# A change to a kernel

A Trainium2 kernel in Tile. Each change is traced through the code before it is run; then its result is given, and at the end why.

## The inputs

From the reference program:

~~~python
D_MODEL = 1024
BATCH = 1
SEQ = 1024
DEPTH = 2
GRID_W = 64
CTX_LEN = 256
HEAD_DIM = 64
ROPE_THETA = 10000.0
EPS = 1e-6
ATTN_SCALE = HEAD_DIM ** -0.5
Q_BLOCK = 128
ATT_WIDTH = D_MODEL // 2
ATT_HEADS = ATT_WIDTH // HEAD_DIM
ATT_KV_HEADS = ATT_HEADS // 4
ATT_GROUP = ATT_HEADS // ATT_KV_HEADS
ATT_KV_WIDTH = ATT_KV_HEADS * HEAD_DIM
POOL_WINDOWS = (2, 4, 8, 16)
POOL_WIDTH = D_MODEL // 4
POOL_GROUP_DIM = POOL_WIDTH // len(POOL_WINDOWS)
NA_WIDTH = D_MODEL // 4
NA_HEADS = NA_WIDTH // HEAD_DIM
NA_KH_MAX = 8
NA_KW = 16
MIX_WIDTH = ATT_WIDTH + POOL_WIDTH + NA_WIDTH
IN_SPLITS = (ATT_WIDTH, ATT_KV_WIDTH, ATT_KV_WIDTH, ATT_WIDTH,
             POOL_WIDTH, POOL_WIDTH,
             NA_WIDTH, NA_WIDTH, NA_WIDTH, NA_WIDTH)
IN_OFFSETS = tuple(int(o) for o in np.cumsum((0,) + IN_SPLITS))
IN_WIDTH = IN_OFFSETS[-1]
SPLIT_POINTS = IN_OFFSETS[1:-1]
kernel_name = "hybrid_parallel_heads_diffusion_block"
_drawn_inputs = setup_inputs
def setup_inputs(seed: int = 0) -> dict:
    key = jax.random.key(seed)
    ks = jax.random.split(key, 16)
    f32 = jnp.float32
    n = lambda k, shape: jax.random.normal(k, shape, f32)
    return {
        "x": n(ks[0], (BATCH, SEQ, D_MODEL)),
        "c": n(ks[1], (BATCH, D_MODEL)),
        "ctx": n(ks[2], (BATCH, CTX_LEN, D_MODEL)),
        "c_ctx": n(ks[3], (D_MODEL,)),
        "norm_gain": 1.0 + 0.02 * n(ks[4], (DEPTH, D_MODEL)),
        "w_mod": 0.5 * D_MODEL ** -0.5 * n(ks[5], (DEPTH, D_MODEL, 3 * D_MODEL)),
        "b_mod": 0.02 * n(ks[6], (DEPTH, 3 * D_MODEL)),
        "w_in": D_MODEL ** -0.5 * n(ks[7], (DEPTH, D_MODEL, IN_WIDTH)),
        "att_q_gain": 1.0 + 0.02 * n(ks[8], (DEPTH, HEAD_DIM)),
        "att_k_gain": 1.0 + 0.02 * n(ks[9], (DEPTH, HEAD_DIM)),
        "pool_w": POOL_GROUP_DIM ** -0.5 * n(ks[10], (DEPTH, len(POOL_WINDOWS), POOL_GROUP_DIM, POOL_GROUP_DIM)),
        "pool_scale": 1.0 + 0.02 * n(ks[11], (DEPTH, POOL_WIDTH)),
        "na_q_gain": 1.0 + 0.02 * n(ks[12], (DEPTH, HEAD_DIM)),
        "na_k_gain": 1.0 + 0.02 * n(ks[13], (DEPTH, HEAD_DIM)),
        "na_rpb": 0.1 * n(ks[14], (DEPTH, NA_HEADS, 2 * NA_KH_MAX - 1, 2 * NA_KW - 1)),
        "w_out": MIX_WIDTH ** -0.5 * n(ks[15], (DEPTH, MIX_WIDTH, D_MODEL)),
    }
def setup_inputs(seed=0):
    import zlib
    import numpy as np
    out = dict(_drawn_inputs(seed))
    spreads = {}
    factors = {'ctx': 5.203,
     'norm_gain': 8.0,
     'b_mod': 4.77,
     'att_q_gain': 8.0,
     'att_k_gain': 8.0,
     'pool_scale': 8.0,
     'na_q_gain': 8.0,
     'na_k_gain': 8.0,
     'na_rpb': 28.187}
    for name, (base, spread) in spreads.items():
        noise = np.random.default_rng([zlib.crc32(name.encode()), seed]).standard_normal(out[name].shape)
        drawn = base * np.exp(spread * noise) if base else spread * noise
        out[name] = __import__('jax').numpy.asarray(drawn.astype(out[name].dtype))
    for name, factor in factors.items():
        out[name] = (out[name] * factor).astype(out[name].dtype)
    return out
~~~

## The kernel

This version passes the check below. Parts that the changes do not touch are left out, as marked.

~~~python
from contextlib import ExitStack
import concourse.bass as bass
import concourse.tile as tile
from concourse import mybir
from concourse._compat import with_exitstack
F32 = mybir.dt.float32
F32R = mybir.dt.float32r
BF16 = mybir.dt.bfloat16
AF = mybir.ActivationFunctionType
ALU = mybir.AluOpType
AX = mybir.AxisListType
PSUM = bass.MemoryType.PSUM
DRAM = bass.MemoryType.DRAM
P = 128
D = 1024
SEQ = 1024
CTX = 256
NT = SEQ + CTX
DEPTH = 2
KT = D // P
NTL = SEQ // P
NTT = NT // P
HD = 64
EPS = 1e-6
NEG = -1e30
PB = 7
QB = 7
GA_SHIFTS = [[(), (0, 1), (2, 3), ()], [(4, 5), (6, 7), (8, 9), ()], [(10, 11), (12, 13), (14, 15), ()], [(16, 17), (18, 19), (), ()], [(), (), (), ()]]
C_AQ, C_AK, C_AG, C_BZ, C_NQ, C_NV, C_NG = 0, 512, 768, 1280, 1792, 2304, 2560
POOL_W = (2, 4, 8, 16)
RPB_PAD = 64
RPB_H = 15 * 31
RPB_S = 2 * RPB_PAD + DEPTH * 4 * RPB_H
def na_keys(j):
    if j < 2:
        return 0, 4, 6 - 2 * j
    if j < 6:
        return j - 2, 5, None
    return 4, 4, 14 - 2 * j
# ... lines 40 to 42 left out
    def __init__(self):
        self.q = []
    def later(self, k, fn):
        self.q.append((k, fn))
    def tick(self):
        due = [fn for k, fn in self.q if k <= 0]
        self.q = [(k - 1, fn) for k, fn in self.q if k > 0]
        for fn in due:
            fn()
    def flush(self):
        while self.q:
            self.tick()
# ... lines 55 to 62 left out
):
    nc = tc.nc
    PE, ACT, DVE, POOL, SP = nc.tensor, nc.scalar, nc.vector, nc.gpsimd, nc.sync
    def pool(name, bufs=1, space=None, side=None):
        kw = {}
        if space is not None:
            kw["space"] = space
        if space is not DRAM:
            kw["reuse_waits"] = "tile"
        if side is not None:
            kw["side"] = side
        return tc.tile_pool(name=name, bufs=bufs, **kw)
# ... lines 75 to 80 left out
    ps_b = [pss.tile([P, 512], F32, name=f"ps_b{i}") for i in range(3)]
    ps_c = pss.tile([P, 512], F32, name="ps_c")
# ... lines 83 to 85 left out
    def use_banks(kind):
        wide.px.close()
        wp_ = wide.px.enter_context(pool(f"psw{wide.b}_{wide.n}", 1, PSUM))
        n, w = (4, 512) if kind == "one" else (2, 1024)
        wide.t = [wp_.tile([P, w], F32, name=f"ps_w{i}") for i in range(n)]
    def ps_wide(name):
        wide.n += 1
        return wide.t[wide.n % len(wide.t)]
    ps_pair = ps_bank = ps_wide
    def ps_one(name):
        wide.b += 1
        return ps_b[wide.b % 3]
    def ps_acc(name):
        return ps_c
    def dt_(shape, name, dt=F32):
        return dram.tile(shape, dt, name=name)
# ... lines 102 to 112 left out
    ident = const.tile([P, P], F32, name="ident")
    SP.dma_start(out=ident, in_=k_ident)
    ones = const.tile([P, 64], F32, name="ones")
    DVE.memset(ones, 1.0)
    onec = const.tile([P, 1], F32, name="onec")
    DVE.memset(onec, 1.0)
    cmask = const.tile([P, 64], F32, name="cmask")
    SP.dma_start(out=cmask, in_=k_mask)
    edge = const.tile([P, 2, 16], F32, name="edge")
    gcol = const.tile([P, 4, DEPTH], F32, name="gcol")
    def load_gains():
        for i, g in enumerate((na_k_gain, att_k_gain, att_q_gain, na_q_gain)):
            for hf in range(2):
                SP.dma_start(out=gcol[hf * 64:(hf + 1) * 64, i, :], in_=g.rearrange("l d -> d l"))
        DVE.tensor_scalar(out=gcol[:, 2:4], in0=gcol[:, 2:4], scalar1=0.125, scalar2=None, op0=ALU.mult)
        SP.dma_start(out=edge, in_=k_edge)
    hh = const.tile([P, KT, NT], F32R, name="hh")
    hl = const.tile([P, KT, NT], F32R, name="hl")
    cvec = const.tile([P, KT, 2], F32, name="cvec")
    acol = const.tile([P, DEPTH, 2, KT], F32, name="acol")
    bcol = const.tile([P, DEPTH, 2, KT], F32, name="bcol")
    nbcol = const.tile([P, DEPTH, 2, KT], F32, name="nbcol")
    def rsqrt(v, n, tag):
        t = small.tile([P, n], F32, tag=tag + "t", name="rs_t")
        y = small.tile([P, n], F32, tag=tag + "y", name="rs_y")
        a = small.tile([P, n], F32, tag=tag + "a", name="rs_a")
        ACT.activation(out=t, in_=v, func=AF.Ln)
        ACT.activation(out=y, in_=t, func=AF.Exp, scale=-0.5)
        DVE.tensor_tensor(out=a, in0=y, in1=y, op=ALU.mult)
        DVE.scalar_tensor_tensor(out=a, in0=a, scalar=-0.5, in1=v, op0=ALU.mult, op1=ALU.mult)
        DVE.scalar_tensor_tensor(out=y, in0=a, scalar=1.5, in1=y, op0=ALU.add, op1=ALU.mult)
        return y
    def sigmoid(dst, src):
        ACT.activation(out=dst, in_=src, func=AF.Exp, scale=-1.0)
        ACT.activation(out=dst, in_=dst, func=AF.Ln, bias=onec)
        ACT.activation(out=dst, in_=dst, func=AF.Exp, scale=-1.0)
    def mod_part(l, c0, wpool, wbufs):
        st = _Env()
        def step(k):
            if k == 0:
                st.b = wpool.tile([P, 256], F32, name="bmod")
# ... lines 154 to 157 left out
            t = wpool.tile([P, D], F32, name="wmod", bufs=wbufs)
# ... lines 159 to 162 left out
            if k == KT - 1:
                m = wpool.tile([P, 256], F32, name="msb")
# ... lines 165 to 169 left out
    def mod_cols(l):
        g = small.tile([P, KT], F32, tag="gcol", name="gcol")
        SP.dma_start(out=g, in_=norm_gain[l].rearrange("(k p) -> p k", p=P))
        for v in range(2):
            SP.dma_start(out=bcol[:, l, v, :], in_=modd[l][v, 0:D].rearrange("(k p) -> p k", p=P))
            s = small.tile([P, KT], F32, tag="scol", name="scol")
            SP.dma_start(out=s, in_=modd[l][v, D:2 * D].rearrange("(k p) -> p k", p=P))
            DVE.scalar_tensor_tensor(out=acol[:, l, v, :], in0=s, scalar=1.0, in1=g, op0=ALU.add, op1=ALU.mult)
            DVE.tensor_scalar(out=nbcol[:, l, v, :], in0=bcol[:, l, v, :], scalar1=-1.0, scalar2=None, op0=ALU.mult)
    def rows3(t):
        return t.rearrange("p (k c) -> p k c", c=P)
    def h_norm(xts, hp, keep):
        n = len(xts)
        ss = small.tile([P, 4], F32, tag="lnss", name="lnss")
        outs = []
        for i, xt in enumerate(xts):
            if keep:
                o = rows3(hp.tile([P, D], F32, name="xn", bufs=4))
# ... lines 188 to 192 left out
        vv = small.tile([P, 4], F32, tag="lnv", name="lnv")
# ... lines 194 to 198 left out
    def h_steps(l, t0, xns, hp, tname="htmp"):
# ... lines 200 to 202 left out
        def step(k):
            ps = ps_one("ps_ht")
            for i in range(n):
                PE.transpose(ps[:, i * P:(i + 1) * P], xns[i][:, k, :], ident)
            a, b, nb = acol[:, l, v, k:k + 1], bcol[:, l, v, k:k + 1], nbcol[:, l, v, k:k + 1]
            dst = hh[:, k, t0 * P:t0 * P + w]
            ACT.activation(out=dst, in_=ps[:, :w], func=AF.Identity, scale=a, bias=b)
            tmp = hp.tile([P, 512], F32, name=tname, bufs=2)
            POOL.tensor_scalar(out=tmp[:, :w], in0=dst.bitcast(F32), scalar1=1.0, scalar2=nb, op0=ALU.mult, op1=ALU.add)
            DVE.scalar_tensor_tensor(out=hl[:, k, t0 * P:t0 * P + w], in0=ps[:, :w], scalar=a, in1=tmp[:, :w],
                                     op0=ALU.mult, op1=ALU.subtract)
        return [lambda k=k: step(k) for k in range(KT)]
    def x_rows(t):
        return x[0, t * P:(t + 1) * P, :] if t < NTL else ctx_in[0, (t - NTL) * P:(t - NTL + 1) * P, :]
    def split_w(pair, raw, cols):
        ACT.activation(out=pair[0][:, cols], in_=raw, func=AF.Copy)
        DVE.tensor_tensor(out=pair[1][:, cols], in0=raw, in1=pair[0][:, cols].bitcast(F32), op=ALU.subtract)
    CHUNKS = ((0, 4), (4, 4), (8, 2))
# ... lines 221 to 227 left out
    vrow = pm.tile([40, P], F32, name="vrow")
# ... lines 229 to 231 left out
    sel = pm.tile([P, 2], F32, name="sel")
    SP.dma_start(out=sel, in_=k_sel)
    def mod_load(j):
        blk = stg.tile([P, KT, 256], F32, name="wmod", bufs=4)
        for i in range(2):
            SP.dma_start(out=blk[:, :, i * P:(i + 1) * P],
                         in_=w_mod[0, :, i * D + j * P:i * D + (j + 1) * P].rearrange("(k p) c -> p k c", p=P))
        return blk
    def mod_rows(blk):
        ps = ps_acc("ps_mod")
        for k in range(KT):
            g = k % 4 * 32
            PE.matmul(ps[g:g + 32, 0:256], csel[:, k, :], blk[:, k, :], start=(k < 4), stop=(k >= 4))
        m = pm.tile([P, 256], F32, name="mrows", bufs=2)
        ACT.activation(out=m, in_=ps[:, 0:256], func=AF.Copy)
        return m
    def mod_set(j, m):
        ps = ps_one("ps_sel")
        for i in range(2):
            PE.matmul(ps[:, 2 * i:2 * i + 2], m[:, i * P:(i + 1) * P], sel, start=True, stop=True)
        DVE.tensor_scalar(out=acol[:, 0, :, j], in0=ps[:, 2:4], scalar1=vcol[:, 32 + j:33 + j], scalar2=vcol[:, 16 + j:17 + j],
                          op0=ALU.add, op1=ALU.mult)
        DVE.tensor_scalar(out=bcol[:, 0, :, j], in0=ps[:, 0:2], scalar1=vcol[:, 24 + j:25 + j], scalar2=None, op0=ALU.add)
        DVE.tensor_scalar(out=nbcol[:, 0, :, j], in0=bcol[:, 0, :, j], scalar1=-1.0, scalar2=None, op0=ALU.mult)
    def load_x(t0, n, tiles):
        for i, xt in enumerate(tiles):
            SP.dma_start(out=xt, in_=rows3(x_rows(t0 + i)))
        return tiles
    blocks = [mod_load(0)]
    x0 = load_x(0, 4, [rows3(pm.tile([P, D], F32, name="xt", bufs=8)) for _ in range(4)])
    ps = ps_one("ps_v")
    PE.transpose(ps[:, 0:40], vrow, ident[0:40, 0:40])
    vcol = pm.tile([P, 40], F32, name="vcol")
    DVE.tensor_copy(vcol, ps[:, 0:40])
    DVE.tensor_scalar(out=vcol[:, 32:40], in0=vcol[:, 32:40], scalar1=1.0, scalar2=None, op0=ALU.add)
    csig = pm.tile([P, 16], F32, name="csig")
# ... lines 268 to 270 left out
    csel = pm.tile([P, KT, 32], F32, name="csel")
# ... lines 272 to 274 left out
    def emit_bias(kz):
        z = kz.tile([64, RPB_PAD], F32, name="rpbz")
        DVE.memset(z, 0.0)
        SP.dma_start(out=rpbd[:, 0:RPB_PAD], in_=z)
        SP.dma_start(out=rpbd[:, RPB_S - RPB_PAD:], in_=z)
        SP.dma_start(out=rpbd[:, RPB_PAD:RPB_S - RPB_PAD],
                     in_=na_rpb.rearrange("l h a b -> (l h a b)").unsqueeze(0).to_broadcast([64, DEPTH * 4 * RPB_H]))
    def head(src, h, kind, cols):
        return src[h // 2, kind, h % 2 * 64:(h % 2 + 1) * 64, cols]
    def load_parts(t, src, h, cols, top=0):
        for kind in range(2):
            i = kind ^ top
            SP.dma_start(out=t[i * 64:(i + 1) * 64].bitcast(F32), in_=head(src, h, kind, cols))
    for l in range(DEPTH):
        last = l == DEPTH - 1
        ntq = NTL if last else NTT
        chunks = ((0, 512), (512, 512)) if last else ((0, 512), (512, 512), (1024, 256))
        lag = _Lag()
        env = _Env()
# ... lines 294 to 297 left out
        def fill(n=1):
            for _ in range(n):
                if todo:
                    todo.pop(0)()
        def load_w_tile(cols, k):
            wh = wp.tile([P, 512], F32R, name="wh", bufs=9)
            wl = wp.tile([P, 512], F32R, name="wl", bufs=9)
            raw = wp.tile([P, 512], F32, name="wraw", bufs=4)
            o = 0
            for c0, w in cols:
                SP.dma_start(out=raw[:, o:o + w], in_=w_in[l, k * P:(k + 1) * P, c0:c0 + w])
                o += w
            split_w((wh, wl), raw[:, :o], slice(0, o))
            return wh, wl
        def load_w(cols):
            return [load_w_tile(cols, k) for k in range(KT)]
        def proj_tok(W, t, n, off=0):
            ps = ps_bank("ps_tok")
            ts_ = slice(t * P, (t + 1) * P)
            for k in range(KT):
                wh, wl = W[k]
                a, b = hh[:, k, ts_], hl[:, k, ts_]
                PE.matmul(ps[:, :n], a, wh[:, off:off + n], start=(k == 0), stop=False)
                PE.matmul(ps[:, :n], a, wl[:, off:off + n], start=False, stop=False)
                PE.matmul(ps[:, :n], b, wh[:, off:off + n], start=False, stop=(k == KT - 1))
            return ps
        def feat_step(ps, W, k, f, t0, n):
            wh, wl = W[k]
            fs, ts_ = slice(f * P, (f + 1) * P), slice(t0, t0 + n)
            PE.matmul(ps[:, :n], wh[:, fs], hh[:, k, ts_], start=(k == 0), stop=False)
            PE.matmul(ps[:, :n], wh[:, fs], hl[:, k, ts_], start=False, stop=False)
            PE.matmul(ps[:, :n], wl[:, fs], hh[:, k, ts_], start=False, stop=(k == KT - 1))
        def proj_feat(W, f, t0, n, bank=None):
            ps = (bank or ps_bank)("ps_feat")
            for k in range(KT):
                feat_step(ps, W, k, f, t0, n)
            return ps
        def silu_to(dst, ps, n):
            s = wp.tile([P, 512], F32, name="sig", bufs=2)
            sigmoid(s[:, :n], ps)
            DVE.tensor_tensor(out=dst, in0=ps, in1=s[:, :n], op=ALU.mult)
        ntok = SEQ if last else NT
        L = ntok + (24 if last else 32)
        streams = [(0, 8, SEQ)] + ([] if last else [(SEQ, 24 + SEQ, CTX)])
        def pool_mix(f):
            z = zt[:, f]
            sa = pb.tile([P, NT + 32], F32, name="sa", tag="sa")
            sb = pb.tile([P, NT + 32], F32, name="sb", tag="sb")
            pl = pb.tile([P, NT], F32, name="pl")
# ... lines 347 to 361 left out
        def pool_out(f, pl):
            wbd = pb.tile([P, P], F32, name="wbd", bufs=2)
# ... lines 364 to 366 left out
            psc = pb.tile([P, 1], F32, name="psc", bufs=2)
# ... lines 368 to 374 left out
        def pool_in(f, t0, n, ps):
            if f < 2:
                o = t0 + (8 if t0 < SEQ else 24)
                ACT.activation(out=zt[:, f, o:o + n], in_=ps[:, :n], func=AF.Copy)
            else:
                silu_to(ub[:, f - 2, t0:t0 + n], ps[:, :n], n)
        W = load_w([(C_BZ, 512)]) if l else []
        if not l:
            banks = [ps_bank("ps_feat") for _ in range(4)]
            rows = None
            x1 = [rows3(pm.tile([P, D], F32, name="xt", bufs=8)) for _ in range(4)]
            for j in range(KT + 4):
# ... lines 387 to 393 left out
                if j == KT - 1:
                    load_gains()
                    x2 = load_x(NTL, 2, [rows3(pm.tile([P, D], F32, name="xt", bufs=8)) for _ in range(2)])
# ... lines 397 to 410 left out
        nv = lp.tile([P, NTT, 256], F32, name="nv")
        av = lp.tile([P, NTT, 128], F32, name="av")
# ... lines 413 to 415 left out
        zt = pb.tile([P, 2, NT + 32], F32, name="zt")
        ub = pb.tile([P, 2, NT], F32, name="ub")
        DVE.memset(zt[:, :, 0:8], 0.0)
        DVE.memset(zt[:, :, 8 + SEQ:24 + SEQ], 0.0)
        if not last:
            DVE.memset(zt[:, :, 24 + NT:32 + NT], 0.0)
        if not l:
            for f in range(4):
                pool_in(f, 0, 512, banks[f])
            fill(2)
        for t0, n in chunks[1 - last:]:
            for f in range(4):
                pool_in(f, t0, n, proj_feat(W, f, t0, n))
# ... lines 429 to 440 left out
        W = load_w([(C_NG, 256)])
        for t in range(ntq):
            ps = proj_tok(W, t, 256)
            g = wp.tile([P, 512], F32, name="gate", bufs=2)
# ... lines 445 to 452 left out
        W = load_w([(C_AK, 256), (C_NV, 256)])
        ipx = ExitStack()
        def open_ip():
            env.ip = ipx.enter_context(pool(f"ip{l}"))
            ip = env.ip
            cs, sn = [ip.tile([P, NTL, 64], F32, name=n) for n in ("cos", "sin")]
# ... lines 459 to 461 left out
            for nm, gain in (("k", att_k_gain), ("q", att_q_gain)):
                g = ip.tile([P, 64], F32, name="g" + nm)
# ... lines 464 to 466 left out
                ct = ip.tile([P, NTL, 64], F32, name="ct" + nm)
                st = ip.tile([P, NTL, 64], F32, name="st" + nm)
# ... lines 469 to 478 left out
        def qk_norm(ps, nh, t, rope):
            ip = env.ip
            w = nh * 64
            sq = ip.tile([P, 512], F32, name="sq", bufs=2)
            ACT.activation(out=sq[:, :w], in_=ps, func=AF.Square)
            ss = small.tile([P, 8], F32, tag="qss", name="qss")
            DVE.reduce_sum(out=ss[:, :nh], in_=sq[:, :w].rearrange("p (h d) -> p h d", d=64), axis=AX.X)
            v = small.tile([P, 8], F32, tag="qv", name="qv")
            DVE.tensor_scalar(out=v[:, :nh], in0=ss[:, :nh], scalar1=1.0 / HD, scalar2=EPS, op0=ALU.mult, op1=ALU.add)
            y = rsqrt(v[:, :nh], nh, "qk")
            xn = ip.tile([P, 512], F32, name="qkn", bufs=3)
# ... lines 490 to 495 left out
            r = ip.tile([P, 512], F32, name="qkr", bufs=3)
            r2 = ip.tile([P, 512], F32, name="qkr2", bufs=1)
# ... lines 498 to 509 left out
        def qk_store(xr, np_, t, gain, dst):
# ... lines 511 to 513 left out
            hi = env.ip.tile([P, 4, P], F32R, name="qkhi", bufs=3)
            lo = env.ip.tile([P, 4, P], F32R, name="qklo", bufs=3)
# ... lines 516 to 535 left out
        W = load_w([(C_AQ, 512)])
# ... lines 537 to 543 left out
        W = load_w([(C_NQ, 512)])
# ... lines 545 to 556 left out
        W = load_w([(C_AG, 512)])
        gates = []
        def gate_tok(t):
            ps = proj_tok(W, t, 512)
            g = wp.tile([P, 512], F32, name="gate", bufs=2)
            silu_to(g, ps, 512)
            SP.dma_start(out=agc[t - NTL], in_=g)
        def gate_feat(f, t0, n):
            ps = proj_feat(W, f, t0, n, ps_one if f == 3 else None)
            g = wp.tile([P, 512], F32, name="gate", bufs=2)
            silu_to(g, ps, 512)
            SP.dma_start(out=agd[f, :, t0:t0 + n], in_=g)
# ... lines 569 to 579 left out
        tab_bufs = [(ak_.tile([P, 14, 64], F32, name=f"ntab{i}"), ak_.tile([P, 10, 64], F32, name=f"itab{i}")) for i in range(2)]
        def kst():
            return ak_.tile([P, NT], F32R, name="kst", bufs=6)
        def load_high(src, h):
            k1 = kst()
            for i in range(2):
                SP.dma_start(out=k1[i * 64:(i + 1) * 64].bitcast(F32), in_=head(src, h, 1, slice(0, NT)))
            return k1
        def load_gk(g):
            k1, k2 = load_high(kad, g), kst()
            SP.dma_start(out=k2[64:128].bitcast(F32), in_=head(kad, g, 0, slice(0, NT)))
            POOL.memset(k2[0:64].bitcast(F32), 0.0)
            POOL.memset(k2[0:1].bitcast(F32), 1.0)
            return k1, k2
        def na_table(h):
            T, I = tab_bufs[h % 2]
            for qr in range(2):
                off = RPB_PAD + (l * 4 + h) * RPB_H + (1 - qr) * 31 + 15
                SP.dma_start(out=T[qr * 64:(qr + 1) * 64],
                             in_=bass.AP(rpbd.tensor, rpbd.offset + off, [[RPB_S - 1, 64], [31, 14], [1, 64]]))
            POOL.tensor_tensor(out=T, in0=T, in1=cmask.unsqueeze(1).to_broadcast([P, 14, 64]), op=ALU.add)
        def na_inner(h):
            T, I = tab_bufs[h % 2]
            POOL.tensor_copy(I, T[:, 2:12])
            POOL.memset(I[0:64, 8:10], NEG)
            POOL.memset(I[64:128, 0:1], NEG)
            POOL.memset(I[64:128, 9:10], NEG)
        def load_nq(h, c0, n):
            t = ak_.tile([P, 512], F32R, name="nq", tag="q", bufs=QB)
            load_parts(t[:, :n], qnd, h, slice(c0, c0 + n), 1 - h % 2)
            return t
        cur = {}
        def na_keys_load(pr):
            heads = (2 * pr, 2 * pr + 1)
            k1 = [load_high(knd, h) for h in heads]
            k2 = kst()
            SP.dma_start(out=k2.bitcast(F32), in_=knd[pr, 0])
            cur["k", pr] = [(k1[hi], k2[hi * 64:(hi + 1) * 64]) for hi in range(2)]
        def na_tables(pr):
            for h in range(2):
                na_table(2 * pr + h)
        def na_inners(pr):
            for h in range(2):
                na_inner(h)
        def na_q(pr, cc):
            cur["q", pr, cc] = [load_nq(2 * pr + hi, cc * 512, 512 if cc < 2 else 256) for hi in range(2)]
# ... lines 626 to 631 left out
        def store_u(f, t0, n, u, eng=DVE):
            dst = hh[:, f, t0:t0 + n]
            ACT.activation(out=dst, in_=u, func=AF.Copy)
            eng.tensor_tensor(out=hl[:, f, t0:t0 + n], in0=u, in1=dst.bitcast(F32), op=ALU.subtract)
        def pool_u(f, t0, n):
            u = ap_.tile([P, 512], F32, name="fin", tag="fin", bufs=4)
            SP.dma_start(out=u[:, :n], in_=upd[f, :, t0:t0 + n])
            store_u(4 + f, t0, n, u[:, :n])
        def pair_unit(t, f, qs, ks, kbase, vs, k0, nk, tabs, gsrc):
# ... lines 641 to 646 left out
            def scores(hi):
                q1, q2 = qs(hi)
                k1, k2 = ks[hi]
                S = ps_pair("ps_s")
# ... lines 651 to 656 left out
                m = small.tile([P, 1], F32, tag="m2", name="m2")
                DVE.reduce_max(out=m, in_=S[:, 768:1024], axis=AX.X)
                if nk:
                    m1 = small.tile([P, 1], F32, tag="m1", name="m1")
# ... lines 661 to 663 left out
                nm = small.tile([P, 1], F32, tag="nm", name="nm")
                DVE.tensor_scalar(out=nm, in0=m, scalar1=-1.0, scalar2=None, op0=ALU.mult)
                st.s[hi] = S, nm
            def weights(hi):
                if hi == 0:
                    st.gate = ap_.tile([P, P], F32, name="ngate", bufs=3)
                    SP.dma_start(out=st.gate, in_=gsrc)
                    st.rg = ap_.tile([P, P], F32, name="rg", bufs=3)
                S, nm = st.s[hi]
                p = ap_.tile([P, 1024], F32, name="prob", tag="prob", bufs=PB)
                sm = small.tile([P, 1], F32, tag="sm", name="sm")
                ACT.activation(out=p[:, base:1024], in_=S[:, base:1024], func=AF.Exp, bias=nm, accum_out=sm)
                r = small.tile([P, 1], F32, tag="rr", name="rr")
                DVE.reciprocal(out=r, in_=sm)
                POOL.tensor_scalar(out=st.rg[:, hi * 64:(hi + 1) * 64], in0=st.gate[:, hi * 64:(hi + 1) * 64], scalar1=r,
                                   scalar2=0.0, op0=ALU.mult, op1=ALU.add)
                st.p[hi] = p
            def transposes(hi):
                p = st.p[hi]
                blocks = [p[:, base + i * P:base + (i + 1) * P] for i in range(nt)] + ([st.rg] if hi else [])
                pt = ap_.tile([P, 1024], F32, name="probt", tag="prob", bufs=PB)
                for i0 in range(0, len(blocks), 4):
                    part = blocks[i0:i0 + 4]
                    T = ps_one("ps_t")
                    for i, b in enumerate(part):
                        PE.transpose(T[:, i * P:(i + 1) * P], b, ident)
                    o = pt[:, i0 * P:(i0 + len(part)) * P]
                    ACT.activation(out=o, in_=T[:, :len(part) * P], func=AF.Copy)
                st.pt[hi] = pt
            def values():
                o_ps = ps_acc("ps_o")
                for i, kt in enumerate(tiles):
                    for hi in range(2):
                        PE.matmul(o_ps[hi * 64:(hi + 1) * 64, 0:P], vs(hi, kt), st.pt[hi][:, i * P:(i + 1) * P],
                                  start=(i == 0), stop=(i == nt - 1))
                u = ap_.tile([P, P], F32, name="una", bufs=2)
                DVE.tensor_tensor(out=u, in0=o_ps[:, 0:P], in1=st.pt[1][:, nt * P:(nt + 1) * P], op=ALU.mult)
                store_u(f, t * P, P, u, POOL)
            return scores, weights, transposes, values
        units, before = [], {}
        def early(i, fn):
            before.setdefault(max(i, 0), []).append(fn)
        order = [0, 1, 6, 7, 4, 5, 2, 3] + list(range(NTL, ntq))
        for pr in range(2):
            s0 = len(units)
            units += [("n", pr, t) for t in order]
            early(s0, lambda pr=pr: na_q(pr, 1))
            if not last:
                early(s0 + 4, lambda pr=pr: na_q(pr, 2))
            if pr == 0:
                early(s0 + 3, lambda: na_keys_load(1))
                early(s0 + 5, lambda: na_tables(1))
                early(len(units) - 1, lambda: na_q(1, 0))
                early(len(units) + 1, lambda: na_inners(1))
            else:
                early(s0 + 4, lambda: gk(0))
        if not last:
            for g in range(2):
                for pr in range(2):
                    early(len(units) - 2, lambda f=2 * g + pr: ctx_q(f))
                    units += [("c", 2 * g + pr, t) for t in range(NTL, NTT)]
        early(len(units) - 4, lambda: gk(1))
        for i, (f, (t0, n)) in enumerate([(f, c) for f in range(2) for c in chunks]):
            early(2 + 2 * i, lambda f=f, t0=t0, n=n: pool_u(f, t0, n))
        def ctx_q(f):
            cur["cq", f] = []
            for hi in range(2):
                t2 = ap_.tile([P, 2, CTX], F32R, name="cq", tag="fin", bufs=4)
                load_parts(t2[:, 0], qad, 2 * f + hi, slice(SEQ, NT))
                POOL.memset(t2[0:64, 1].bitcast(F32), 0.0)
                SP.dma_start(out=t2[64:128, 1].bitcast(F32), in_=head(qad, 2 * f + hi, 1, slice(SEQ, NT)))
                cur["cq", f].append(t2)
        def make_unit(kind, pr, t):
            if kind == "n":
                cc = t // 4
                qt = cur["q", pr, cc]
                ts_ = slice((t - 4 * cc) * P, (t - 4 * cc + 1) * P)
                if t < NTL:
                    k0, nk, tr = na_keys(t)
                    tabs = [[b.rearrange("p a k -> p (a k)") for b in tb] for tb in tab_bufs]
                    tb = [tabs[hi][1] if tr is None else tabs[hi][0][:, tr * 64:tr * 64 + nk * P] for hi in range(2)]
                else:
                    k0, nk, tb = 0, 0, None
                return pair_unit(t, 6 + pr, lambda hi: (qt[hi][:, ts_], qt[hi][hi * 64:(hi + 1) * 64, ts_]), cur["k", pr], 0,
                                 lambda hi, kt: nv[:, kt, (2 * pr + hi) * 64:(2 * pr + hi + 1) * 64], k0, nk, tb,
                                 ngd[t, :, pr * P:(pr + 1) * P])
            f, g = pr, pr // 2
            cq = cur["cq", f]
            ts_ = slice((t - NTL) * P, (t - NTL + 1) * P)
            return pair_unit(t, f, lambda hi: (cq[hi][:, 0, ts_], cq[hi][:, 1, ts_]), [gk(g)] * 2, 0,
                             lambda hi, kt: av[:, kt, g * 64:(g + 1) * 64], 0, 0, None,
                             agc[t - NTL, :, f * P:(f + 1) * P])
        gks = {}
        def gk(g):
            if g not in gks:
                gks[g] = load_gk(g)
            return gks[g]
        def ga_unit(cc, g, pr):
            f = 2 * g + pr
            cs = slice(cc * 512, (cc + 1) * 512)
            st = _Env()
            st.q1, st.q2, st.mx = [None] * 2, [None] * 2, [None] * 2
            st.p, st.acc = {}, [None] * 2
            def shift(i):
                hi, j = divmod(i, 10)
                if j == 0:
                    for lst in (st.q1, st.q2):
                        lst[hi] = ak_.tile([P, 512], F32R, name="gq", tag="q", bufs=QB)
                        load_parts(lst[hi], qad, 2 * f + hi, cs)
                    st.mx[hi] = small.tile([P, 4, 3], F32, tag="gmx", name="gmx")
                q1, mx = st.q1[hi], st.mx[hi]
                k1 = gk(g)[0]
                S = ps_one("ps_m")
                if j < 8:
                    qt, half = divmod(j, 2)
                    PE.matmul(S, q1[:, qt * P:(qt + 1) * P], k1[:, half * 512:(half + 1) * 512], start=True, stop=True)
                    DVE.reduce_max(out=mx[:, qt, half:half + 1], in_=S, axis=AX.X)
                    return
                q0 = 2 * (j - 8)
                for i in range(2):
                    PE.matmul(S[:, i * 256:(i + 1) * 256], q1[:, (q0 + i) * P:(q0 + i + 1) * P], k1[:, SEQ:NT], start=True, stop=True)
                DVE.reduce_max(out=mx[:, q0:q0 + 2, 2], in_=S.rearrange("p (a b) -> p a b", a=2), axis=AX.X)
                if j < 9:
                    return
                nn = small.tile([P, 4], F32R, tag="gnn", name="gnn")
                DVE.tensor_reduce(out=nn, in_=mx, op=ALU.max, axis=AX.X, negate=True)
                row = dt_([1, 512], "gmrow")
                SP.dma_start(out=row.rearrange("o (i p) -> (o p) i", p=P), in_=nn.bitcast(F32))
                SP.dma_start(out=st.q2[hi][0:1, :].bitcast(F32), in_=row)
            def scores(hi, kp):
                k1, k2 = gk(g)
                S = ps_pair("ps_st").rearrange("p (a b) -> p a b", a=2)
                for i in range(2):
                    kc = slice((2 * kp + i) * P, (2 * kp + i + 1) * P)
                    PE.matmul(S[:, i, :], k1[:, kc], st.q1[hi], start=True, stop=False)
                    PE.matmul(S[:, i, :], k2[:, kc], st.q2[hi], start=False, stop=True)
                p = ap_.tile([P, 2, 512], F32, name="gp", tag="prob", bufs=PB)
                ACT.activation(out=p, in_=S, func=AF.Exp)
                st.p[hi, kp] = p
                pf = p.rearrange("p a b -> p (a b)")
                if kp == 1:
                    st.acc[hi] = ap_.tile([P, 1024], F32, name="gacc", tag="prob", bufs=PB)
                    POOL.tensor_tensor(out=st.acc[hi], in0=st.p[hi, 0].rearrange("p a b -> p (a b)"), in1=pf, op=ALU.add)
                elif kp > 1:
                    eng = DVE if kp == 4 else POOL
                    eng.tensor_tensor(out=st.acc[hi], in0=st.acc[hi], in1=pf, op=ALU.add)
                if kp == 4:
                    DVE.tensor_tensor(out=st.acc[hi][:, 0:512], in0=st.acc[hi][:, 0:512], in1=st.acc[hi][:, 512:1024], op=ALU.add)
            def values(kp, i):
                if kp == 0 and i == 0:
                    st.o = ps_acc("ps_go")
                kt = 2 * kp + i
                for hi in range(2):
                    PE.matmul(st.o[hi * 64:(hi + 1) * 64, :], av[:, kt, g * 64:(g + 1) * 64], st.p[hi, kp][:, i, :],
                              start=(kt == 0), stop=(kt == NTT - 1))
                if kt == NTT - 1:
                    st.osb = ap_.tile([P, 512], F32, name="gosb", tag="fin", bufs=4)
                    ACT.activation(out=st.osb, in_=st.o, func=AF.Copy)
            def finish():
                s_ps = ps_one("ps_gs")
                for hi in range(2):
                    PE.matmul(s_ps[hi * 64:(hi + 1) * 64, :], ones, st.acc[hi][:, 0:512], start=True, stop=True)
                gt = ap_.tile([P, 512], F32, name="ggate", tag="fin", bufs=4)
                SP.dma_start(out=gt, in_=agd[f, :, cs])
                r0 = ap_.tile([P, 512], F32, name="gr0", tag="fin", bufs=4)
                ACT.activation(out=r0, in_=s_ps, func=AF.Ln)
                ACT.activation(out=r0, in_=r0, func=AF.Exp, scale=-1.0)
                t1 = ap_.tile([P, 512], F32, name="gt1", tag="fin", bufs=4)
                DVE.tensor_tensor(out=t1, in0=s_ps, in1=r0, op=ALU.mult)
                DVE.scalar_tensor_tensor(out=t1, in0=t1, scalar=-2.0, in1=r0, op0=ALU.add, op1=ALU.mult)
                POOL.tensor_tensor(out=gt, in0=gt, in1=st.osb, op=ALU.mult)
                DVE.scalar_tensor_tensor(out=t1, in0=t1, scalar=-1.0, in1=gt, op0=ALU.mult, op1=ALU.mult)
                store_u(f, cc * 512, 512, t1)
            return shift, scores, values, finish
        gunits = [ga_unit(cc, g, pr) for cc in range(2) for g in range(2) for pr in range(2)]
        NS = 20
        shifts = [lambda i=i: gunits[0][0](i) for i in range(NS)]
        use_banks("pair")
        first = make_unit(*units[0])
        for hi in range(2):
            first[0](hi)
        gates[-1]()
        wst.close()
        prex = ExitStack()
        pre = prex.enter_context(pool(f"pre{l}", side="right"))
        ap_ = attx.enter_context(pool(f"attp{l}", side="right"))
        prev = [None, None]
        nun = len(units)
        for n, u in enumerate(units + [None, None]):
            for fn in before.get(n, ()):
                fn()
            fns = (make_unit(*u) if n else first) if u else None
            p1, p2 = prev
            for hi in range(2):
                if fns and n:
                    fns[0](hi)
                if p1:
                    p1[2](hi)
                if fns:
                    fns[1](hi)
                if hi == 0 and shifts and n >= nun - 9:
                    shifts.pop(0)()
            if shifts and n >= nun - 9:
                shifts.pop(0)()
            if p2:
                p2[3]()
            prev = [fns, p1]
        while shifts:
            shifts.pop(0)()
        wo = [(pre.tile([P, D], F32R, name="woh0"), pre.tile([P, D], F32R, name="wol0"))]
        for i in range(2):
            raw = pre.tile([P, 512], F32, name="woraw")
            SP.dma_start(out=raw, in_=w_out[l, 0:P, i * 512:(i + 1) * 512])
            split_w(wo[0], raw, slice(i * 512, (i + 1) * 512))
        nu = len(gunits)
        for i in range(nu):
            shift, scores, values, finish = gunits[i]
            pv = gunits[i - 1] if i else None
            nx = gunits[i + 1] if i + 1 < nu else None
            for kp in range(5):
                m = GA_SHIFTS[kp] if nx else [()] * 4
                lagv = None
                if kp:
                    lagv = lambda h, kp=kp: values(kp - 1, h)
                elif pv:
                    lagv = lambda h: pv[2](4, h)
                scores(0, kp)
                for j in m[0]:
                    nx[0](j)
                if lagv:
                    lagv(0)
                    lagv(1)
                for j in m[1]:
                    nx[0](j)
                scores(1, kp)
                for j in m[2]:
                    nx[0](j)
                for j in m[3]:
                    nx[0](j)
                if kp == 2 and pv:
                    pv[3]()
        gunits[-1][2](4, 0)
        gunits[-1][2](4, 1)
        gunits[-1][3]()
        attx.close()
        lay.close()
        with prex, pool(f"op{l}") as op:
            raws = [op.tile([P, D], F32, name=f"woraw{i}") for i in range(3)]
            y = op.tile([P, D], F32, name="yg")
            gb = op.tile([P, D], F32, name="gateb")
            for k in range(1, KT):
                raw = raws[k % 3]
                SP.dma_start(out=raw, in_=w_out[l, k * P:(k + 1) * P, :])
                wo.append((op.tile([P, D], F32R, name=f"woh{k}"), op.tile([P, D], F32R, name=f"wol{k}")))
                split_w(wo[k], raw, slice(0, D))
            def proj_out(t):
                ps = ps_pair("ps_y").rearrange("p (a b) -> p a b", a=2)
                ts_ = slice(t * P, (t + 1) * P)
                def step(k):
                    oh, ol = wo[k]
                    a, b = hh[:, k, ts_], hl[:, k, ts_]
                    for i2 in range(2):
                        cs = slice(i2 * 512, (i2 + 1) * 512)
                        PE.matmul(ps[:, i2, :], a, oh[:, cs], start=(k == 0), stop=False)
                        PE.matmul(ps[:, i2, :], a, ol[:, cs], start=False, stop=False)
                        PE.matmul(ps[:, i2, :], b, oh[:, cs], start=False, stop=(k == KT - 1))
                return ps, step
            todo = []
            for t0, n in CHUNKS[:2] if last else CHUNKS:
                SP.dma_start(out=gb, in_=modd[l][0 if t0 < NTL else 1, 2 * D:3 * D].unsqueeze(0).to_broadcast([P, D]))
                xts = []
                for i in range(n):
                    t = t0 + i
                    ts_ = slice(t * P, (t + 1) * P)
                    xt = op.tile([P, D], F32, name="xr", bufs=4)
                    SP.dma_start(out=xt, in_=x_rows(t) if l == 0 else xs[t])
                    if t % NTL == 0:
                        pair = [proj_out(t + i2) for i2 in range(2)]
                        for k in range(KT):
                            for _, f in pair:
                                f(k)
                        ps = pair.pop(0)[0]
                    elif pair:
                        ps = pair.pop(0)[0]
                    else:
                        ps, f = proj_out(t)
                        for k in range(KT):
                            f(k)
                    DVE.tensor_tensor(out=y, in0=ps.rearrange("p a b -> p (a b)"), in1=gb, op=ALU.mult)
                    DVE.tensor_tensor(out=xt, in0=xt, in1=y, op=ALU.add)
                    if last:
                        SP.dma_start(out=out[0, ts_, :], in_=xt)
                    elif t < NTL:
                        SP.dma_start(out=xs[t], in_=xt)
                    xts.append(xt)
                    for s in todo[:4]:
                        s()
                    todo = todo[4:]
                if not last:
                    todo += h_steps(l + 1, t0, h_norm([rows3(xt) for xt in xts], op, True), op)
            for s in todo:
                s()
            todo = []
def _constants():
    import numpy as np
    ident = np.eye(P, dtype=np.float32)
    t = np.arange(SEQ)
    inv = (np.float32(10000.0) ** (-np.arange(16, dtype=np.float32) / np.float32(16))).astype(np.float32)
    cos = np.zeros((SEQ, 2, 2, 16), np.float32)
    sin = np.zeros((SEQ, 2, 2, 16), np.float32)
    for a, pos in enumerate((t // 64, t % 64)):
        ang = pos.astype(np.float32)[:, None] * inv[None, :]
        for hf in range(2):
            cos[:, a, hf] = np.cos(ang)
            sin[:, a, hf] = np.sin(ang) * np.float32(-1.0 if hf == 0 else 1.0)
    tok = lambda m: np.ascontiguousarray(m.reshape(NTL, P, 64).transpose(1, 0, 2))
    col = np.arange(64)
    c0 = np.clip(col - 8, 0, 48)
    okc = (col[None, :] >= c0[:, None]) & (col[None, :] < c0[:, None] + 16)
    mask = np.tile(np.where(okc, 0.0, NEG).astype(np.float32), (2, 1))
    sel = np.zeros((P, 2), np.float32)
    for g in range(4):
        sel[32 * g, 0] = sel[32 * g + 1, 1] = 1.0
    edge = np.zeros((P, 2, 16), np.float32)
    for g, w in enumerate(POOL_W):
        i = np.concatenate((np.arange(8), np.arange(SEQ - 8, SEQ)))
        cnt = np.minimum(i + w // 2 - 1, SEQ - 1) - np.maximum(i - w // 2, 0) + 1
        edge[g % 2 * 64:(g % 2 + 1) * 64, g // 2] = np.float32(w) / cnt.astype(np.float32)
    return {"k_ident": ident, "k_cos": tok(cos), "k_sin": tok(sin), "k_mask": mask, "k_edge": edge, "k_sel": sel}
_INS = ['x', 'c', 'ctx', 'c_ctx', 'norm_gain', 'w_mod', 'b_mod', 'w_in', 'att_q_gain', 'att_k_gain',
        'pool_w', 'pool_scale', 'na_q_gain', 'na_k_gain', 'na_rpb', 'w_out']
_OUTS = [((1, 1024, 1024), 'float32')]
def kernel(**inputs):
    import numpy as _np
    import concourse.bacc as _bacc
    import concourse.tile as _tile
    from concourse import mybir as _mybir
    from concourse.bass_utils import run_bass_kernel_spmd as _run
    nc = _bacc.Bacc("TRN2", target_bir_lowering=False, num_devices=1)
    arrays, args = {}, []
    for name in _INS:
        a = _np.ascontiguousarray(inputs[name])
        arrays[f"in_{name}_dram"] = a
        args.append(nc.dram_tensor(f"in_{name}_dram", a.shape, _mybir.dt.from_np(a.dtype), kind="ExternalInput").ap())
    for name, a in _constants().items():
        arrays[f"in_{name}_dram"] = a
        args.append(nc.dram_tensor(f"in_{name}_dram", a.shape, _mybir.dt.from_np(a.dtype), kind="ExternalInput").ap())
    for i, (shape, dtype) in enumerate(_OUTS):
        dt = _mybir.dt.from_np(_np.dtype(dtype))
        args.append(nc.dram_tensor(f"out_{i}_dram", shape, dt, kind="ExternalOutput").ap())
    with _tile.TileContext(nc) as tc:
        hybrid_block_kernel(tc, *args)
    r = _run(nc, [arrays], core_ids=[0])
    got = tuple(r.results[0][f"out_{i}_dram"] for i in range(len(_OUTS)))
    return got[0]
~~~

## The check

Each version is built for the chip and then run in the instruction-level simulator with its race detector on. The run must end, and the outputs must be finite and agree with the reference within bounds. A version can fail by a data race, a semaphore race, a deadlock, NaN or inf, wrong values, a read of memory that it has not written, or a refusal by the build. The simulator fills memory that was never written with NaN and refuses most reads of bytes that still belong to an earlier tile. Tile gives a tile its slot at its first write; tiles of one tag take their slots in the order in which the code first writes them, while other ready work may be reordered; a deadlock over slots is found when the kernel is built.

## Change 1, to the kernel above

~~~diff
--- before.py
+++ after.py
@@ -861,9 +861,9 @@
                     p1[2](hi)
                 if fns:
                     fns[1](hi)
-                if hi == 0 and shifts and n >= nun - 9:
+                if hi == 0 and shifts and n >= nun - (8 if last else 10):
                     shifts.pop(0)()
-            if shifts and n >= nun - 9:
+            if shifts and n >= nun - (8 if last else 10):
                 shifts.pop(0)()
             if p2:
                 p2[3]()
~~~

### Trace

1. Hunk lines. The first changed line alters when the odd-position pop of `shifts` begins: `nun - 9` becomes `nun - 8` for the last layer and `nun - 10` otherwise. The second alters the end-of-iteration pop in the same way. Touched through `gunits[0][0]`: tag "q" (`bufs=QB`, 7), tag of `kst` (6), `ps_one` banks, small tags `gmx`/`gnn`, and the `gmrow` DRAM tile. No shape, new name or new operand appears.

2. Trip counts. In the last layer `ntq` is 8, so units are 8+8 and `nun`=16; the start moves from n=7 to n=8. In layer 0 `ntq` is 10, so units are 10+10+8 and `nun`=28; the start moves from n=19 to n=18. The loop runs to n=`nun`+1. Last layer: n=8..17 gives 10 trips, 20 pops, exactly `NS = 20`. Layer 0: n=18..29 would offer 24; the list empties at n=27. Question: can a shift be dropped? `while shifts: shifts.pop(0)()` follows the loop, so none can be, and `if shifts` guards an empty list.

3. Layer 0, tag "q". `na_q(1, 0)` comes at n=9, `na_q(1, 1)` at 10, `na_q(1, 2)` at 14. With `order` 0,1,6,7,4,5,2,3,8,9, the cc=0 pair serves units 10,11,16,17, cc=1 serves 12..15, and cc=2 serves 18,19. Shift 0 at n=18 follows `fns[0](0)` and writes q1[0] and q2[0]. Scores of unit 17 are already in the code, so only the cc=2 pair is outstanding: 2+2=4 of 7. Shift 10 falls at n=23, after unit 19, giving 4 gq tiles. The write order of the tag stays nq then gq, and at these counts neither of the two gq allocations waits for a later reader.

4. Last layer, tag "q". At n=8, `na_q(1, 1)` is in `before[8]`; `na_q(1, 0)` came at n=7. Unit 7 has ended the pr=0 pairs' scores, so 4 nq plus 2 gq make 6. Shift 10 comes at n=13, after `scores(0)` of unit 13 (t=5, cc=1, the pair's final unit). That frees head 0's cc=1 tile: 2+1+2 remain, and q1[1], q2[1] make exactly 7. Does anything still need a later release? No; the old start put shift 10 at n=12, where 2+2+2+2=8 had to wait for unit 13, so the new placement is looser.

5. `kst` slots. Pair 0 holds 3 tiles, and `na_keys_load(1)` at n=3 brings the count to 6. In the last layer `gk(0)` is now first called by shift 0 at n=8, before its `early` entry at 12; `if g not in gks` prevents a second load. Pair 0's keys had their final read at unit 7, so 3 slots are free for its 2 tiles. At n=12 `gk(1)` takes the third and waits for pair 1 after unit 15 for its other tile. That tile, k2, is read only by group 1 score matmuls, after the unit loop, so unit 15 does not depend on it. Layer 0 loads `gk(0)` at n=14, before n=18, and `gk(1)` at n=24 after pair 1's unit 19.

6. PSUM. `S = ps_one("ps_m")` is written by matmul and consumed by `DVE.reduce_max` within one call; the transposes' `T` is consumed by an ACT copy in its own call. No `ps_one` tile stays open across the moved pop, so a shifted rotation merely alters which whole 2 KiB bank is next. The Trainium skill's PSUM page says two engines on one bank and quadrant collide; these are tile accesses, whose order Tile tracks. Each matmul uses `start=True, stop=True`; for j 8 and 9 the halves are disjoint columns written completely, so clearing has_written bits loses no sum.

7. Values and first writes. Does an earlier start read unwritten `qad`, `kad` or `mx`? The calls still run i=0..19 in sequence: j=0..7 fill mx columns 0 and 1, j=8 and 9 column 2, and only then does `tensor_reduce` read mx. `load_parts` fills q2 before `st.q2[hi][0:1, :]` replaces row 0. `kad` was already being read by `gk(0)` at n=14 in layer 0. The `qad` stores are in left-out lines; `ctx_q(0)` at n=18 reads columns 1024 on, and the projection emitting them stands ahead of this loop (`W = load_w([(C_AQ, 512)])`), as does the following gate projection.

8. Other tags. "prob" and "fin" are not allocated by `shift`, and `before` is unchanged. The calls in `shift` keep their count and sequence for `gmx`, `gnn` and `gmrow`, so the recycling order of `gmx` and `gnn` is unchanged. The body of `scores` in `pair_unit` is partly left out; nothing in the change reaches it.

9. Forecast: a pass. The riskiest new access is the gq load at shift 0 in layer 0, one unit earlier; it is closed by unit 17 being the final reader of cc=0, leaving 4 of `QB = 7`. No fault was met on any path traced.

Verdict before the run: it passes the check (chance of passing: 96 in 100).

### Result

The version passed the check.

## Why change 1 passed

A near version deadlocked:

~~~text
DeadlockException: Deadlock detected!
Tile kst_11184 (needed by I-11185, InstDMACopy from kernel.py::586) is waiting for a slot of tag 'kst' (without tag= or offset=, a tile's tag is its name) of pool 'attk1' (bufs=6); all of that tag's slots are held by kst_10492, kst_10495, kst_10498, kst_10900, kst_10903, kst_10906.
Tile nq_11333 (needed by I-11334, InstDMACopy from kernel.py::287) is waiting for a slot of tag 'q' of pool 'attk1' (bufs=7); all of that tag's slots are held by gq_11177, gq_11180, nq_10500, nq_10503, nq_11242, nq_11245, nq_11330.
[cut]
~~~

From that version to this one:

~~~diff
--- before.py
+++ after.py
@@ -862,7 +862,7 @@
                 if fns:
                     fns[1](hi)
-                if hi == 0 and shifts and n >= nun - 10:
+                if hi == 0 and shifts and n >= nun - (8 if last else 10):
                     shifts.pop(0)()
-            if shifts and n >= nun - 10:
+            if shifts and n >= nun - (8 if last else 10):
                 shifts.pop(0)()
             if p2:
~~~

In the last layer `nun` is 16, so `(8 if last else 10)` starts the shifts at n=8. The place to check is `gk(0)`, first called inside shift 0: pair 0 and pair 1 each hold 3 of the 6 `kst` slots, so its tiles need pair 0's keys released. Pair 0's scores end with unit 7, ahead of n=8 in the code. `na_q(1, 0)` at n=7 and `na_q(1, 1)` at n=8 also come before the first gq tiles.

The near version used 10 there too: start n=6, between `scores(0)` and `scores(1)` of unit 6, with unit 7 still to come. Its message fits. `kst_11184`, likely `k1` of `gk(0)`, finds six slots held. Two gq tiles, the last pair 0 queries and three pair 1 queries fill tag "q", and `nq_11333` waits. The message shows the full slots. What kept the remaining pair 0 reads from running is not shown, because it is cut.

The passing kernel's start at n=7 left only unit 7's `scores(1)` after shift 0. In layer 0, 10 gives n=18, after `gk(0)` at n=14 and pair 0's last unit at n=9.

On a chip. No chip run of this version is shown, and a pass in the simulator leaves that open.

The trace in hindsight. Steps 4 and 5 decided it: both recount correctly, with 6 of 7 "q" slots at n=8, exactly 7 at n=13, and pair 0's three `kst` slots free after unit 7. Step 9 ranked layer 0's gq load first, which is the only start that this change moves earlier; the near version, which moved the last layer's start earlier too, failed in pool `attk1`, the last layer, whose tags steps 4 and 5 had closed. The result settles, for the simulator, step 7's doubt over the left-out `qad` stores and step 5's late second tile of `gk(1)`. The release point in step 5 rested on pair-unit scores that are partly left out.

To carry over. When work that allocates from shared tags is moved earlier in an interleaved loop, and PE keeps the order in which the code is written, check in each layer, with its own unit count, that the final readers of the slots it needs precede in the code its first matmul on the tiles that take those slots.
